# A change to a kernel

A Trainium2 kernel in Tile. Each change is traced through the code before it is run; then its result is given, and at the end why.

## The inputs

From the reference program:

~~~python
D_MODEL = 1024
BATCH = 1
SEQ = 256
DEPTH = 1
DEC_BATCH = 1
DEC_SEQ = 512
PAST_LEN = 128
HEAD_DIM = 64
N_HEADS_A = D_MODEL // (2 * HEAD_DIM)
N_HEADS_B = D_MODEL // (2 * HEAD_DIM)
N_KV_B = 2
GQA_GROUP = N_HEADS_B // N_KV_B
WIDTH_A = N_HEADS_A * HEAD_DIM
WIDTH_B = N_HEADS_B * HEAD_DIM
MIX_WIDTH = WIDTH_A + WIDTH_B
KV_WIDTH_B = N_KV_B * HEAD_DIM
IN_COLS = 3 * WIDTH_A + WIDTH_B + 2 * KV_WIDTH_B
DILATED_BRANCHES = ((128, 1), (512, 4), (2048, 16))
WINDOW_B = 128
BLOCK_B = 128
ROPE_THETA = 500000.0
ROPE_DIM = HEAD_DIM // 4
D_FF = 4 * D_MODEL
EPS = 1e-6
NEG_BIG = -1e30
kernel_name = "hymba_dilated_swa_encoder"
_drawn_inputs = setup_inputs
def setup_inputs(seed: int = 0) -> dict:
    key = jax.random.key(seed)
    ks = jax.random.split(key, 16)
    f32 = jnp.float32
    def gain(k, n):
        return 1.0 + 0.01 * jax.random.normal(k, (DEPTH, n), f32)
    return {
        "x_prompt": jax.random.normal(ks[0], (BATCH, SEQ, D_MODEL), f32),
        "x_sample": jax.random.normal(ks[1], (DEC_BATCH, DEC_SEQ, D_MODEL), f32),
        "norm_attn": gain(ks[2], D_MODEL),
        "w_in": jax.random.normal(ks[3], (DEPTH, D_MODEL, IN_COLS), f32) * D_MODEL ** -0.5,
        "q_norm_a": gain(ks[4], HEAD_DIM),
        "k_norm_a": gain(ks[5], HEAD_DIM),
        "q_norm_b": gain(ks[6], HEAD_DIM),
        "k_norm_b": gain(ks[7], HEAD_DIM),
        "sink_b": 0.5 * jax.random.normal(ks[8], (DEPTH, N_HEADS_B), f32),
        "out_norm_a": gain(ks[9], WIDTH_A),
        "out_norm_b": gain(ks[10], WIDTH_B),
        "w_o": jax.random.normal(ks[11], (DEPTH, MIX_WIDTH, D_MODEL), f32) * MIX_WIDTH ** -0.5,
        "norm_mlp": gain(ks[12], D_MODEL),
        "w_up": jax.random.normal(ks[13], (DEPTH, D_MODEL, D_FF), f32) * D_MODEL ** -0.5,
        "w_down": jax.random.normal(ks[14], (DEPTH, D_FF, D_MODEL), f32) * D_FF ** -0.5,
    }
def setup_inputs(seed=0):
    import zlib
    import numpy as np
    out = dict(_drawn_inputs(seed))
    spreads = {}
    factors = {'norm_attn': 4.259,
     'q_norm_a': 8.0,
     'k_norm_a': 8.0,
     'q_norm_b': 8.0,
     'k_norm_b': 8.0,
     'sink_b': 8.0,
     'out_norm_a': 8.0,
     'out_norm_b': 8.0,
     'norm_mlp': 7.547}
    for name, (base, spread) in spreads.items():
        noise = np.random.default_rng([zlib.crc32(name.encode()), seed]).standard_normal(out[name].shape)
        drawn = base * np.exp(spread * noise) if base else spread * noise
        out[name] = __import__('jax').numpy.asarray(drawn.astype(out[name].dtype))
    for name, factor in factors.items():
        out[name] = (out[name] * factor).astype(out[name].dtype)
    return out
~~~

## The kernel

This version passes the check below. Lines that stand in the diff are not repeated here, as marked.

~~~python
from contextlib import ExitStack
import concourse.bass as bass
import concourse.tile as tile
from concourse import mybir
from concourse._compat import with_exitstack
from concourse.masks import make_identity
F32 = mybir.dt.float32
F32R = mybir.dt.float32r
AF = mybir.ActivationFunctionType
ALU = mybir.AluOpType
AX = mybir.AxisListType
P = 128
D = 1024
HD = 64
NF = 32
FC = 4
EPS = 1e-6
# ... lines 18 to 24 stand in the diff
    sb = ctx.enter_context(tc.tile_pool(name="sb", bufs=1))
    ps = ctx.enter_context(tc.tile_pool(name="ps", bufs=1, space=bass.MemoryType.PSUM))
    def heap(shape, dt, name):
        return sb.tile(shape, dt, tag="heap", name=name, bufs=NHEAP)
    def acc(name):
        return ps.tile([P, 512], F32, tag="acc", name=name, bufs=4)
    def att(name):
        return ps.tile([P, 512], F32, tag="att", name=name, bufs=4)
    ident = sb.tile([P, P], F32, name="ident")
    make_identity(nc, ident)
# ... lines 35 to 47 stand in the diff
    def load_w(src, shape, name):
        with tc.high_priority(offset=600):
            raw = sb.tile(shape, F32, tag="raw", name=name + "r", bufs=3)
            hi = sb.tile(shape, F32R, tag="whi", name=name + "h", bufs=NW)
            lo = sb.tile(shape, F32R, tag="wlo", name=name + "l", bufs=NW)
# ... lines 53 to 68 stand in the diff
        nc.tensor.matmul(out, xh, wl, start=False, stop=False)
        nc.tensor.matmul(out, xl, wh, start=False, stop=stop)
    junk_n = [0]
    def junk(w=512):
# ... lines 73 to 79 stand in the diff
    def load_x(b):
        b.xT = []
        per = 1024 // b.n
        for u in range(8 // per):
# ... lines 84 to 123 stand in the diff
        sq = junk()[:, :w]
        nc.scalar.activation(sq, pt[:, :w], AF.Square, scale=rxt)
        sm = sb.tile([P, 3, 8], F32, tag="sm3", name=name + "s", bufs=4)
        nc.vector.reduce_sum(sm[:, 0, :nh], sq.rearrange("p (h d) -> p h d", d=HD), axis=AX.X)
        rsqrt_mean(sm[:, 2, :nh], sm[:, 0, :nh], HD, sm[:, 1, :nh])
        nc.gpsimd.tensor_scalar(sm[:, 0, :nh], sm[:, 2, :nh], rxt, None, op0=ALU.mult)
        qn = sb.tile([P, 8, HD], F32, tag="t2", name=name, bufs=NT2)
        nc.vector.tensor_mul(qn[:, :nh], pt[:, :w].rearrange("p (h d) -> p h d", d=HD),
                             sm[:, 0, :nh, None].to_broadcast([P, nh, HD]))
        return qn
    def rope(t, qn, parts, name):
        tmp = sb.tile([P, 2, 8, 16], F32, tag="rp", name=name, bufs=2)
        for h0, nh, g in parts:
            hs = slice(h0, h0 + nh)
            for i, tab in ((0, T1), (1, T2)):
                nc.gpsimd.tensor_tensor(tmp[:, i, hs], qn[:, hs, 0:16],
                                        tab[:, t, g, None, :].to_broadcast([P, nh, 16]), op=ALU.mult)
        h0, h1 = parts[0][0], parts[-1][0] + parts[-1][1]
        hs = slice(h0, h1)
        nc.gpsimd.tensor_sub(qn[:, hs, 0:8], tmp[:, 0, hs, 0:8], tmp[:, 1, hs, 8:16])
        nc.gpsimd.tensor_add(qn[:, hs, 8:16], tmp[:, 0, hs, 8:16], tmp[:, 1, hs, 0:8])
    def to_T(qn, npair, name):
        pt = att(name)
        for i in range(npair):
            nc.tensor.transpose(pt[:, i * P:(i + 1) * P],
                                qn[:, 2 * i:2 * i + 2].rearrange("p h d -> p (h d)"), ident)
        return pt
    def gained(hi, lo, src, g):
        nc.scalar.activation(hi, src, AF.Copy, scale=gv[:, g:g + 1])
        nc.vector.scalar_tensor_tensor(lo, src, gv[:, g:g + 1], hi.bitcast(F32),
                                       op0=ALU.mult, op1=ALU.subtract)
    def hilo(b, name):
        if b is P_:
            t = heap([P, 2, 2, b.n], F32R, name)
            return t[:, 0], t[:, 1]
        return [heap([P, 2, b.n], F32R, name + x) for x in "hl"]
    def evac_qkA(b, half):
        q = hilo(b, f"qA{b.nm}{half}")
        k = hilo(b, f"kA{b.nm}{half}")
# ... lines 163 to 282 stand in the diff
        if grp == 1:
            e = sb.tile([P, 4, 8], F32, tag="sink", name=f"e{b.nm}", bufs=1)
            nc.vector.tensor_sub(e[:, :b.nt], NM[:, ts, hs],
                                 nsink[:, None, :].to_broadcast([P, b.nt, 8]))
            nc.scalar.activation(e[:, :b.nt], e[:, :b.nt], AF.Exp)
            nc.vector.tensor_add(LS[:, ts, hs], LS[:, ts, hs], e[:, :b.nt])
        nc.vector.reciprocal(LS[:, ts, hs], LS[:, ts, hs])
        sm = sb.tile([P, 3, 4], F32, tag="smo", name=f"smo{b.nm}{grp}", bufs=2)
        for t in range(b.nt):
            o = b.o[grp][:, t]
            o3 = o.rearrange("p (h d) -> p h d", d=HD)
            nc.vector.tensor_mul(o3, o3, LS[:, b.t0 + t, hs, None].to_broadcast([P, 8, HD]))
            nc.scalar.activation(junk(), o, AF.Square, accum_out=sm[:, 0, t:t + 1])
# ... lines 296 to 308 stand in the diff
            h = sb.tile([P, b.nt, 512], F32, tag="o" + b.nm, name=f"h{b.nm}{n}", bufs=2)
            nc.sync.dma_start(
# ... lines 311 to 323 stand in the diff
        per = 1024 // b.n
        b.hn = [[heap([P, per, b.n], F32R, f"hn{b.nm}{u}{x}") for x in "hl"] for u in range(8 // per)]
        sm = sb.tile([P, 4, 4], F32, tag="smh", name=f"smh{b.nm}", bufs=2)
        for t in range(b.nt):
            for n in range(2):
# ... lines 329 to 383 stand in the diff
            hi = heap([P, D], F32R, f"wd{f}h")
            lo = heap([P, D], F32R, f"wd{f}l")
# ... lines 386 to 397 stand in the diff
    T1 = sb.tile([P, 4, 4, 16], F32, name="T1")
    T2 = sb.tile([P, 4, 4, 16], F32, name="T2")
    MA = sb.tile([P, 896], F32, name="MA")
    MB = sb.tile([P, 384], F32, name="MB")
    nsink = sb.tile([P, 8], F32, name="nsink")
    NM = sb.tile([P, 6, 16], F32, name="NM")
# ... lines 404 to 461 stand in the diff
    f = np.float32
    c = np.ascontiguousarray
    xs, xp = np.asarray(x_sample)[0], np.asarray(x_prompt)[0]
    w = np.asarray(w_in)[0]
    ar = {"x": np.concatenate([xs, xp], 0)}
    ar["xTs"] = c(xs.T.reshape(4, 2, P, 512).transpose(0, 2, 1, 3))
    ar["xTp"] = c(xp.T.reshape(2, 4, P, 256).transpose(0, 2, 1, 3))
    qa, ka, va = w[:, 0:512], w[:, 512:1024], w[:, 1024:1536]
    qb, kb, vb = w[:, 1536:2048], w[:, 2048:2176], w[:, 2176:2304]
    qb = qb.reshape(D, 2, 4, HD).transpose(0, 2, 1, 3).reshape(D, 512)
    cols = [np.concatenate([qa[:, :256], ka[:, :256]], 1), va,
            np.concatenate([qa[:, 256:], ka[:, 256:]], 1), qb]
    for i, m in enumerate(cols):
        ar[f"w_in{i}"] = c(m.reshape(4, 2, P, 512).transpose(0, 2, 1, 3))
    ar["w_in4"] = c(np.concatenate([kb, vb], 1).reshape(2, 4, P, 256).transpose(0, 2, 1, 3))
    ar["w_o"] = c(np.asarray(w_o)[0].reshape(4, 2, P, 2, 512).transpose(3, 0, 2, 1, 4))
    ar["w_up"] = c(np.asarray(w_up)[0].reshape(8, P, NF, P).transpose(2, 1, 0, 3))
    ar["w_down"] = c(np.asarray(w_down)[0])
    ar["gat"] = c(np.asarray(norm_attn)[0].reshape(8, P).T)
    ar["gqk"] = np.stack([np.asarray(g)[0] for g in (q_norm_a, k_norm_a, q_norm_b, k_norm_b)])
    ar["go"] = np.concatenate([np.asarray(out_norm_a)[0], np.asarray(out_norm_b)[0]])[None]
    ar["gm"] = np.asarray(norm_mlp)
    ar["sink"] = np.asarray(sink_b)
    inv = f(500000.0) ** (-np.arange(8, dtype=f) * f(2.0) / f(16))
    ang = np.arange(512, dtype=f)[:, None] * inv[None, :]
    cs = np.stack([np.cos(ang), np.sin(ang)]).astype(f)
    ar["rope"] = c(np.concatenate([cs, cs], -1).reshape(2, 4, P, 16).transpose(2, 0, 1, 3))
    d = np.arange(896)[None, :] - 384 - np.arange(P)[:, None]
    ad = np.abs(d)
    n = (ad <= 64) + 1 * ((d % 4 == 0) & (ad <= 256)) + 1 * (d % 16 == 0)
    ar["mA"] = np.where(n > 0, -np.log(np.maximum(n, 1)), BIG).astype(f)
    d = np.arange(384)[None, :] - P - np.arange(P)[:, None]
    ar["mB"] = np.where(np.abs(d) <= 128, 0.0, BIG).astype(f)
    return ar
def kernel(**inputs):
    import numpy as np
    import concourse.bacc as bacc
    from concourse.bass_utils import run_bass_kernel_spmd
    nc = bacc.Bacc("TRN2", target_bir_lowering=False, num_devices=1)
    arrays = _layouts(**inputs)
    aps = {n: nc.dram_tensor(n, v.shape, mybir.dt.from_np(v.dtype), kind="ExternalInput").ap()
           for n, v in arrays.items()}
    for n, s in (("yp", 256), ("ys", 512)):
        aps[n] = nc.dram_tensor(n, (s, D), F32, kind="ExternalOutput").ap()
    with tile.TileContext(nc) as tc:
        tile_encoder(tc, aps)
    r = run_bass_kernel_spmd(nc, [arrays], core_ids=[0])
    return tuple(r.results[0][n][None] for n in ("yp", "ys"))
~~~

## The check

Each version is built for the chip and then run in the instruction-level simulator with its race detector on. The run must end, and the outputs must be finite and agree with the reference within bounds. A version can fail by a data race, a semaphore race, a deadlock, NaN or inf, wrong values, a read of memory that it has not written, or a refusal by the build. The simulator fills memory that was never written with NaN and refuses most reads of bytes that still belong to an earlier tile. Tile gives a tile its slot at its first write; tiles of one tag take their slots in the order in which the code first writes them, while other ready work may be reordered; a deadlock over slots is found when the kernel is built. The race detector takes semaphore waits and drains, with what follows from them, as order. Queue order serves between TensorE's matmuls and transposes, except in the row-tile case below; on another engine it does not order a compute instruction's write after an earlier compute instruction's read, whatever the distance. It also counts as data races, when nothing orders them, two engines on one PSUM bank and 32-partition quadrant, reads included; two matmuls from different row tiles of one tiling mode into one bank and quadrant; and two Pool instructions in which different Q7 cores both read or both write the same 16 partitions, the cores being counted from each operand's start partition. A wait on an engine's compute instruction covers its earlier compute instructions. Most reads of SBUF or PSUM bytes last written under another tensor's name are refused, padding included.

## Change 1, to the kernel above

~~~diff
--- before.py
+++ after.py
@@ -18,7 +18,11 @@
 BIG = 1e30
 NHEAP = 28
 NW = 3
-NT2 = 8
+NPR = 4
+LAT = 8.0
+MM, TR = 0.216, 0.109
+RATIO = 1.4, 1.4, 0.65, 1.1
+NT2 = 4
 @with_exitstack
 def tile_encoder(ctx: ExitStack, tc: tile.TileContext, a):
     nc = tc.nc
@@ -35,13 +39,43 @@
     mhalf = sb.tile([P, 8], F32, name="mhalf")
     nc.gpsimd.memset(mhalf, -0.5)
     rx = sb.tile([P, 6], F32, name="rx")
-    sx = sb.tile([P, 6], F32, name="sx")
+    ones = sb.tile([P, 1], F32, name="ones")
+    nc.gpsimd.memset(ones, 1.0)
     gat = sb.tile([P, 8], F32, name="gat")
     nc.sync.dma_start(gat, a["gat"])
     def rsqrt_mean(out, ss, n, tmp):
         w = ss.shape[-1]
         nc.vector.tensor_scalar(tmp, ss, 1.0 / n, EPS, op0=ALU.mult, op1=ALU.add)
         nc.gpsimd.tensor_tensor(out, tmp, mhalf[:, :w], op=ALU.pow)
+    clk = [0.0]
+    later = []
+    def tick(c):
+        clk[0] += c
+        while later and later[0][0] <= clk[0]:
+            later.pop(0)[1]()
+    def defer(dt, f):
+        later.append((clk[0] + dt, f))
+    def flush():
+        while later:
+            later.pop(0)[1]()
+    def run(s):
+        for c in s:
+            tick(c)
+    def pace(main, fill, ratio):
+        f = 0.0
+        for c in main:
+            tick(c)
+            f += c * ratio
+            while f > 0:
+                d = next(fill, 0)
+                if not d:
+                    break
+                tick(d)
+                f -= d
+    def until(fill, done):
+        while not done():
+            c = next(fill)
+            tick(c if c else 1.0)
     def split(raw, hi, lo):
         nc.scalar.activation(hi, raw, AF.Copy)
         nc.vector.tensor_sub(lo, raw, hi.bitcast(F32))
@@ -53,16 +87,25 @@
             nc.sync.dma_start(raw, src)
             split(raw, hi, lo)
         return hi, lo
-    def load_xT(src, k0, nk, n, name):
+    def load_xT(b, u, nk, n):
+        name = f"xT{b.nm}{u}"
         raw = sb.tile([P, nk, n], F32, tag="raw", name=name + "r", bufs=3)
         hi = heap([P, nk, n], F32R, name + "h")
         lo = heap([P, nk, n], F32R, name + "l")
-        nc.sync.dma_start(raw, src)
+        nc.sync.dma_start(raw, a["xT" + b.nm][u])
         for j in range(nk):
-            g = gat[:, k0 + j:k0 + j + 1]
+            k = u * nk + j
+            g = gat[:, k:k + 1]
             nc.scalar.activation(hi[:, j], raw[:, j], AF.Copy, scale=g)
             nc.vector.scalar_tensor_tensor(lo[:, j], raw[:, j], g, hi[:, j].bitcast(F32),
                                            op0=ALU.mult, op1=ALU.subtract)
+        if u == 0:
+            b.xq = heap([P, nk, n], F32, name + "q")
+            nc.scalar.activation(b.xq, raw, AF.Square)
+        else:
+            sq = heap([P, nk, n], F32, name + "q")
+            nc.scalar.activation(sq, raw, AF.Square)
+            nc.gpsimd.tensor_add(b.xq, b.xq, sq)
         return hi, lo
     def mm3(out, xh, xl, wh, wl, start, stop):
         nc.tensor.matmul(out, xh, wh, start=start, stop=False)
@@ -73,7 +116,8 @@
         junk_n[0] += 1
         return sb.tile([P, w], F32, tag="t2", name=f"junk{junk_n[0]}", bufs=NT2)
     class Batch:
-        pass
+        def __init__(self):
+            self.done = set()
     S_, P_ = Batch(), Batch()
     S_.n, S_.t0, S_.nt, S_.nm = 512, 0, 4, "s"
     P_.n, P_.t0, P_.nt, P_.nm = 256, 4, 2, "p"
@@ -84,40 +128,48 @@
             b.xT.append(None)
     def xT_unit(b, u):
         per = 1024 // b.n
-        src = a["xT" + b.nm][u]
-        b.xT[u] = load_xT(src, u * per, per, b.n, f"xT{b.nm}{u}")
+        b.xT[u] = load_xT(b, u, per, b.n)
     def xT_slice(b, k, t):
         per = 1024 // b.n
         h, l = b.xT[k // per]
         j = k % per
         return h[:, j, t * P:(t + 1) * P], l[:, j, t * P:(t + 1) * P]
     def x_stats(b):
+        per = 1024 // b.n
+        pt = att(f"xs{b.nm}")
         for t in range(b.nt):
-            raw = sb.tile([P, D], F32, tag="raw", name=f"xn{b.nm}{t}", bufs=3)
-            nc.sync.dma_start(raw, a["x"][(b.t0 + t) * P:(b.t0 + t + 1) * P, :])
-            nc.scalar.activation(raw, raw, AF.Square, accum_out=sx[:, b.t0 + t:b.t0 + t + 1])
-        s = slice(b.t0, b.t0 + b.nt)
-        tmp = sb.tile([P, 6], F32, tag="sm", name=f"rxt{b.nm}", bufs=4)
-        rsqrt_mean(rx[:, s], sx[:, s], D, tmp[:, :b.nt])
+            for j in range(per):
+                nc.tensor.matmul(pt[:, t:t + 1], b.xq[:, j, t * P:(t + 1) * P], ones,
+                                 start=(t == 0 and j == 0), stop=(t == b.nt - 1 and j == per - 1),
+                                 skip_group_check=True)
+        tmp = sb.tile([P, 4], F32, tag="sm", name=f"rxt{b.nm}", bufs=2)
+        nc.vector.tensor_scalar(tmp[:, :b.nt], pt[:, :b.nt], 1.0 / D, EPS, op0=ALU.mult, op1=ALU.add)
+        nc.gpsimd.tensor_tensor(rx[:, b.t0:b.t0 + b.nt], tmp[:, :b.nt], mhalf[:, :b.nt], op=ALU.pow)
     def project(b, c, width, evac, first=False):
         nk = 1024 // width
-        pts = [acc(f"pj{b.nm}{c}_{t}") for t in range(b.nt)]
+        per = 1024 // b.n
+        pts = None
         for u in range(8 // nk):
             if first:
-                per = 1024 // b.n
                 for v in range(u * nk // per, ((u + 1) * nk - 1) // per + 1):
                     if b.xT[v] is None:
                         xT_unit(b, v)
             wh, wl = load_w(a[f"w_in{c}"][u], [P, nk, width], f"wi{b.nm}{c}_{u}")
-            if first and u == 3:
-                x_stats(b)
+            if pts is None:
+                pts = [acc(f"pj{b.nm}{c}_{t}") for t in range(b.nt)]
             for t in range(b.nt):
                 for j in range(nk):
                     k = u * nk + j
                     xh, xl = xT_slice(b, k, t)
                     mm3(pts[t][:, :width], xh, xl, wh[:, j], wl[:, j], k == 0, k == 7)
+                yield 3 * nk * MM * width / 512
+        if first:
+            x_stats(b)
         for t in range(b.nt):
-            evac(t, pts[t])
+            f = evac(t, pts[t])
+            if f:
+                defer(LAT + 2 * t, f)
+        b.done.add(c)
     def head_norm(b, t, pt, nh, name):
         rxt = rx[:, b.t0 + t:b.t0 + t + 1]
         w = nh * HD
@@ -163,120 +215,183 @@
         def evac(t, pt):
             qn = head_norm(b, t, pt, 8, f"qn{b.nm}{half}_{t}")
             rope(t, qn, ((0, 4, 0), (4, 4, 1)), f"rp{b.nm}{half}_{t}")
-            pT = to_T(qn, 4, f"qT{b.nm}{half}_{t}").rearrange("p (i n) -> p i n", i=4)
-            ts = slice(t * P, (t + 1) * P)
-            gained(q[0][:, :, ts], q[1][:, :, ts], pT[:, 0:2], 0)
-            gained(k[0][:, :, ts], k[1][:, :, ts], pT[:, 2:4], 1)
+            def rest():
+                pT = to_T(qn, 4, f"qT{b.nm}{half}_{t}").rearrange("p (i n) -> p i n", i=4)
+                ts = slice(t * P, (t + 1) * P)
+                gained(q[0][:, :, ts], q[1][:, :, ts], pT[:, 0:2], 0)
+                gained(k[0][:, :, ts], k[1][:, :, ts], pT[:, 2:4], 1)
+            return rest
         return q, k, evac
-    def evac_v(b, name, nh, tag):
+    def v_split(b, t, pt, vt):
+        rxt = rx[:, b.t0 + t:b.t0 + t + 1]
+        src = pt.rearrange("p (h d) -> p h d", d=HD)
+        nc.scalar.activation(vt[:, :, 0], src, AF.Copy, scale=rxt)
+        nc.vector.scalar_tensor_tensor(vt[:, :, 1], src, rxt, vt[:, :, 0].bitcast(F32),
+                                       op0=ALU.mult, op1=ALU.subtract)
+    def evac_v(b):
         v = []
         def evac(t, pt):
-            rxt = rx[:, b.t0 + t:b.t0 + t + 1]
-            if tag is None:
-                vt = heap([P, nh, 2, HD], F32R, f"{name}{t}")
-            else:
-                vt = sb.tile([P, nh, 2, HD], F32R, tag=tag, name=f"{name}{t}", bufs=4)
-            v.append(vt)
-            src = pt.rearrange("p (h d) -> p h d", d=HD)
-            nc.scalar.activation(vt[:, :, 0], src, AF.Copy, scale=rxt)
-            nc.vector.scalar_tensor_tensor(vt[:, :, 1], src, rxt, vt[:, :, 0].bitcast(F32),
-                                           op0=ALU.mult, op1=ALU.subtract)
+            v.append(heap([P, 8, 2, HD], F32R, f"vA{b.nm}{t}"))
+            v_split(b, t, pt, v[t])
         return v, evac
     def evac_qB(b):
         q = [hilo(b, f"qB{b.nm}{i}") for i in range(2)]
         def evac(t, pt):
             qn = head_norm(b, t, pt, 8, f"qnB{b.nm}_{t}")
             rope(t, qn, ((0, 8, 2),), f"rpB{b.nm}_{t}")
-            pT = to_T(qn, 4, f"qTB{b.nm}_{t}").rearrange("p (i n) -> p i n", i=4)
-            ts = slice(t * P, (t + 1) * P)
-            for i in range(2):
-                gained(q[i][0][:, :, ts], q[i][1][:, :, ts], pT[:, 2 * i:2 * i + 2], 2)
+            def rest():
+                pT = to_T(qn, 4, f"qTB{b.nm}_{t}").rearrange("p (i n) -> p i n", i=4)
+                ts = slice(t * P, (t + 1) * P)
+                for i in range(2):
+                    gained(q[i][0][:, :, ts], q[i][1][:, :, ts], pT[:, 2 * i:2 * i + 2], 2)
+            return rest
         return q, evac
     def evac_kvB(b):
-        kk = heap([P, 2, b.n], F32R, f"kB{b.nm}")
-        k = (kk[:, 0], kk[:, 1])
-        v, ev = evac_v(b, f"vB{b.nm}", 2, "vB")
+        kk = heap([P, 1024], F32R, f"kB{b.nm}")
+        vv = kk[:, 512:] if b is P_ else heap([P, 1024], F32R, f"vB{b.nm}")
+        k = (kk[:, 0:b.n], kk[:, b.n:2 * b.n])
+        v = [vv[:, 256 * t:256 * t + 256].rearrange("p (h x d) -> p h x d", h=2, x=2) for t in range(b.nt)]
         def evac(t, pt):
             qn = head_norm(b, t, pt, 2, f"knB{b.nm}_{t}")
             rope(t, qn, ((0, 2, 3),), f"rkB{b.nm}_{t}")
-            pT = to_T(qn, 1, f"kTB{b.nm}_{t}")
-            ts = slice(t * P, (t + 1) * P)
-            gained(k[0][:, ts], k[1][:, ts], pT[:, 0:P], 3)
-            ev(t, pt[:, P:2 * P])
+            v_split(b, t, pt[:, P:2 * P], v[t])
+            def rest():
+                pT = to_T(qn, 1, f"kTB{b.nm}_{t}")
+                ts = slice(t * P, (t + 1) * P)
+                gained(k[0][:, ts], k[1][:, ts], pT[:, 0:P], 3)
+            return rest
         return k, v, evac
-    def attend(b, pair, q, k, v, heads, kt, mask, col, sink):
-        nm = f"{b.nm}{pair}"
-        for g in range(b.nt // 2):
-            qts = (2 * g, 2 * g + 1)
-            lo_k = min(kt(qt)[0] for qt in qts)
-            hi_k = max(kt(qt)[1] for qt in qts)
-            PT = [[heap_pt(f"PT{nm}_{g}{j}{x}") for x in "hl"] for j in range(2)]
-            for qt in qts:
-                k0, k1 = kt(qt)
-                w = (k1 - k0) * P
-                sc = [att(f"sc{nm}_{qt}{j}") for j in range(2)]
-                for x, y in ((0, 0), (0, 1), (1, 0)):
-                    for j in range(2):
-                        pr = slice(j * HD, (j + 1) * HD)
-                        nc.tensor.matmul(sc[j][:, :w], q[x][pr, qt * P:(qt + 1) * P],
-                                         k[y][pr, k0 * P:k1 * P], start=(x + y == 0), stop=(x == 1))
+    def attend(b, groups):
+        small = b is P_
+        steps = [(G, i) for G in groups for i in range(2)]
+        state = {}
+        def scores(G, i):
+            nm, q, k, v, heads, g, kt, mask, col, sink = G
+            qt = 2 * g + i
+            k0, k1 = kt(qt)
+            w = (k1 - k0) * P
+            sc = [att(f"sc{nm}_{qt}{j}") for j in range(2)]
+            for x, y in ((0, 0), (0, 1), (1, 0)):
                 for j in range(2):
-                    h = heads[j]
-                    tt = sb.tile([P, 512], F32, tag="t2", name=f"pr{nm}_{qt}{j}", bufs=NT2)
-                    nm_ap = NM[:, b.t0 + qt, h:h + 1]
-                    nc.vector.tensor_tensor_reduce(
-                        tt[:, :w], sc[j][:, :w], mask(qt, k0, w), scale=1.0,
-                        scalar=BIG if sink is None else sink[:, h - 8:h - 7],
-                        op0=ALU.add, op1=ALU.min, accum_out=nm_ap)
-                    nc.scalar.activation(tt[:, :w], tt[:, :w], AF.Exp, bias=nm_ap, scale=-1.0,
-                                         accum_out=LS[:, b.t0 + qt, h:h + 1])
+                    pr = slice(j * HD, (j + 1) * HD)
+                    nc.tensor.matmul(sc[j][:, :w], q[x][pr, qt * P:(qt + 1) * P],
+                                     k[y][pr, k0 * P:k1 * P], start=(x + y == 0), stop=(x == 1))
+            tts = []
+            for j in range(2):
+                h = heads[j]
+                tt = sb.tile([P, 512], F32, tag="prob", name=f"pr{nm}_{qt}{j}", bufs=NPR)
+                nm_ap = NM[:, b.t0 + qt, h:h + 1]
+                nc.vector.tensor_tensor_reduce(
+                    tt[:, :w], sc[j][:, :w], mask(qt, k0, w), scale=1.0,
+                    scalar=BIG if sink is None else sink[:, h - 8:h - 7],
+                    op0=ALU.add, op1=ALU.min, accum_out=nm_ap)
+                nc.scalar.activation(tt[:, :w], tt[:, :w], AF.Exp, bias=nm_ap, scale=-1.0,
+                                     accum_out=LS[:, b.t0 + qt, h:h + 1])
+                tts.append(tt)
+            state[id(G), i] = tts
+            return 6 * MM * w / 512
+        def probs_T(G, i):
+            nm, q, k, v, heads, g, kt, mask, col, sink = G
+            qt = 2 * g + i
+            k0, k1 = kt(qt)
+            w = (k1 - k0) * P
+            lo_k = min(kt(2 * g)[0], kt(2 * g + 1)[0])
+            if i == 0:
+                if small:
+                    both = [heap([P, 2, 2, 256], F32R, f"PT{nm}_{g}{x}") for x in "hl"]
+                    PT = [[x[:, j] for x in both] for j in range(2)]
+                else:
+                    both = None
+                    PT = [[heap([P, 4, 256], F32R, f"PT{nm}_{g}{j}{x}") for x in "hl"] for j in range(2)]
+                state[id(G)] = PT, both
+            PT, both = state[id(G)]
+            tts = state[id(G), i]
+            qs = slice(i * P, (i + 1) * P)
+            ks = slice(k0 - lo_k, k1 - lo_k)
+            if small:
+                pt = att(f"pt{nm}_{qt}")
+                for j in range(2):
+                    for kb in range(2):
+                        nc.tensor.transpose(pt[:, (2 * j + kb) * P:(2 * j + kb + 1) * P],
+                                            tts[j][:, kb * P:(kb + 1) * P], ident)
+                src = pt.rearrange("p (i n) -> p i n", n=P)
+                hi, lo = (x.rearrange("p j k q -> p (j k) q")[:, :, qs] for x in both)
+                nc.scalar.activation(hi, src, AF.Copy)
+                nc.vector.tensor_sub(lo, src, hi.bitcast(F32))
+            else:
+                for j in range(2):
                     pt = att(f"pt{nm}_{qt}{j}")
-                    for i in range(k1 - k0):
-                        nc.tensor.transpose(pt[:, i * P:(i + 1) * P], tt[:, i * P:(i + 1) * P], ident)
+                    for n in range(k1 - k0):
+                        nc.tensor.transpose(pt[:, n * P:(n + 1) * P], tts[j][:, n * P:(n + 1) * P], ident)
                     src = pt[:, :w].rearrange("p (i n) -> p i n", n=P)
-                    qs = slice((qt - qts[0]) * P, (qt - qts[0] + 1) * P)
-                    ks = slice(k0 - lo_k, k1 - lo_k)
                     nc.scalar.activation(PT[j][0][:, ks, qs], src, AF.Copy)
                     nc.vector.tensor_sub(PT[j][1][:, ks, qs], src, PT[j][0][:, ks, qs].bitcast(F32))
+            return 2 * (k1 - k0) * TR
+        def values(G):
+            nm, q, k, v, heads, g, kt, mask, col, sink = G
+            PT, _ = state[id(G)]
+            lo_k = min(kt(2 * g)[0], kt(2 * g + 1)[0])
+            hi_k = max(kt(2 * g)[1], kt(2 * g + 1)[1])
             po = att(f"po{nm}_{g}")
             first = True
             for j in range(2):
                 for kb in range(lo_k, hi_k):
-                    use = [qt for qt in qts if kt(qt)[0] <= kb < kt(qt)[1]]
-                    q0, q1 = (use[0] - qts[0]) * P, (use[-1] - qts[0] + 1) * P
+                    use = [i for i in range(2) if kt(2 * g + i)[0] <= kb < kt(2 * g + i)[1]]
+                    q0, q1 = use[0] * P, (use[-1] + 1) * P
                     for x in range(2):
                         nc.tensor.matmul(po[:, 256 * j + q0:256 * j + q1], v(kb, j),
                                          PT[j][x][:, kb - lo_k, q0:q1], start=first,
                                          stop=(j == 1 and kb == hi_k - 1 and x == 1),
                                          skip_group_check=True)
                         first = False
-            oT = sb.tile([P, 512], F32, tag="t2", name=f"oT{nm}_{g}", bufs=NT2)
+            oT = sb.tile([P, 512], F32, tag="oT", name=f"oT{nm}_{g}", bufs=2)
             nc.scalar.activation(oT, po, AF.Copy)
+            state[id(G), "o"] = oT
+            return 4 * (hi_k - lo_k) * TR
+        def outs(G):
+            nm, q, k, v, heads, g, kt, mask, col, sink = G
+            oT = state[id(G), "o"]
             pb = att(f"pb{nm}_{g}")
             for i in range(4):
                 nc.tensor.transpose(pb[:, i * P:(i + 1) * P], oT[:, i * P:(i + 1) * P], ident)
             for j in range(2):
                 hc = col(heads[j])
                 nc.vector.reduce_sum(
-                    b.o[heads[j] // 8][:, qts[0]:qts[0] + 2, hc * HD:(hc + 1) * HD],
+                    b.o[heads[j] // 8][:, 2 * g:2 * g + 2, hc * HD:(hc + 1) * HD],
                     pb[:, 256 * j:256 * j + 256].rearrange("p (t x d) -> p t d x", t=2, x=2), axis=AX.X)
-    def heap_pt(name):
-        return heap([P, 4, 256], F32R, name)
-    def attend_A(b, half, q, k, v):
+            return 4 * TR
+        yield scores(*steps[0])
+        for n, (G, i) in enumerate(steps):
+            c = 0
+            if n + 1 < len(steps):
+                c += scores(*steps[n + 1])
+                yield c
+                c = 0
+            c += probs_T(G, i)
+            if i == 0 and n >= 2:
+                c += values(steps[n - 1][0])
+            if i == 1 and n >= 3:
+                c += outs(steps[n - 2][0])
+            yield c
+        yield values(groups[-1])
+        yield outs(groups[-1])
+    def groups_A(b, half, q, k, v):
         for pr in range(2):
             h0 = 4 * half + 2 * pr
-            attend(b, f"A{h0}", (q[0][:, pr], q[1][:, pr]), (k[0][:, pr], k[1][:, pr]),
-                   lambda kb, j, h0=h0: v[kb][:, h0 + j].rearrange("p x d -> p (x d)"),
-                   (h0, h0 + 1), lambda qt: (0, b.nt),
-                   lambda qt, k0, w: MA[:, 384 - P * qt:384 - P * qt + w], lambda h: h, None)
-    def attend_B(b, q, k, v):
+            for g in range(b.nt // 2):
+                yield (f"{b.nm}A{h0}", (q[0][:, pr], q[1][:, pr]), (k[0][:, pr], k[1][:, pr]),
+                       lambda kb, j, h0=h0: v[kb][:, h0 + j].rearrange("p x d -> p (x d)"),
+                       (h0, h0 + 1), g, lambda qt: (0, b.nt),
+                       lambda qt, k0, w: MA[:, 384 - P * qt:384 - P * qt + w], lambda h: h, None)
+    def groups_B(b, q, k, v):
         for pr in range(4):
             qq = q[pr // 2]
-            attend(b, f"B{pr}", (qq[0][:, pr % 2], qq[1][:, pr % 2]), k,
-                   lambda kb, j: v[kb][:, j].rearrange("p x d -> p (x d)"),
-                   (8 + pr, 12 + pr), lambda qt: (max(0, qt - 1), min(b.nt, qt + 2)),
-                   lambda qt, k0, w: MB[:, (k0 - qt + 1) * P:(k0 - qt + 1) * P + w],
-                   lambda h: h - 8, nsink)
+            for g in range(b.nt // 2):
+                yield (f"{b.nm}B{pr}", (qq[0][:, pr % 2], qq[1][:, pr % 2]), k,
+                       lambda kb, j: v[kb][:, j].rearrange("p x d -> p (x d)"),
+                       (8 + pr, 12 + pr), g, lambda qt: (max(0, qt - 1), min(b.nt, qt + 2)),
+                       lambda qt, k0, w: MB[:, (k0 - qt + 1) * P:(k0 - qt + 1) * P + w],
+                       lambda h: h - 8, nsink)
     def mix_norm(b, grp):
         ts = slice(b.t0, b.t0 + b.nt)
         hs = slice(8 * grp, 8 * grp + 8)
@@ -296,13 +411,16 @@
             rsqrt_mean(sm[:, 2, t:t + 1], sm[:, 0, t:t + 1], 512, sm[:, 1, t:t + 1])
             nc.vector.scalar_tensor_tensor(o, o, sm[:, 2, t:t + 1], go[:, 512 * grp:512 * grp + 512],
                                            op0=ALU.mult, op1=ALU.mult)
-            pt = att(f"mx{b.nm}{grp}{t}")
-            for i in range(4):
-                nc.tensor.transpose(pt[:, i * P:(i + 1) * P], o[:, i * P:(i + 1) * P], ident)
-            src = pt.rearrange("p (i n) -> p i n", n=P)
-            ks = slice(4 * grp, 4 * grp + 4)
-            nc.scalar.activation(b.mx[t][0][:, ks], src, AF.Copy)
-            nc.vector.tensor_sub(b.mx[t][1][:, ks], src, b.mx[t][0][:, ks].bitcast(F32))
+    def mix_T(b, grp, t):
+        o = b.o[grp][:, t]
+        m = heap([P, 2, 4, P], F32R, f"mx{b.nm}{grp}{t}")
+        b.mx[t, grp] = m
+        pt = att(f"mx{b.nm}{grp}{t}")
+        for i in range(4):
+            nc.tensor.transpose(pt[:, i * P:(i + 1) * P], o[:, i * P:(i + 1) * P], ident)
+        src = pt.rearrange("p (i n) -> p i n", n=P)
+        nc.scalar.activation(m[:, 0], src, AF.Copy)
+        nc.vector.tensor_sub(m[:, 1], src, m[:, 0].bitcast(F32))
     def out_proj(b):
         b.h = []
         for n in range(2):
@@ -311,13 +429,17 @@
                 h, a["x"][b.t0 * P:(b.t0 + b.nt) * P, n * 512:(n + 1) * 512].rearrange("(t p) d -> p t d", p=P))
             b.h.append(h)
         for n in range(2):
-            pts = [acc(f"wo{b.nm}{n}_{t}") for t in range(b.nt)]
+            pts = None
             for u in range(4):
                 wh, wl = load_w(a["w_o"][n, u], [P, 2, 512], f"wo{b.nm}{n}_{u}")
+                if pts is None:
+                    pts = [acc(f"wo{b.nm}{n}_{t}") for t in range(b.nt)]
                 for t in range(b.nt):
                     for j in range(2):
                         k = 2 * u + j
-                        mm3(pts[t], b.mx[t][0][:, k], b.mx[t][1][:, k], wh[:, j], wl[:, j], k == 0, k == 7)
+                        m = b.mx[t, k // 4]
+                        mm3(pts[t], m[:, 0, k % 4], m[:, 1, k % 4], wh[:, j], wl[:, j], k == 0, k == 7)
+                    yield 6 * MM
             for t in range(b.nt):
                 nc.vector.tensor_add(b.h[n][:, t], b.h[n][:, t], pts[t])
     def mlp_norm(b):
@@ -329,55 +451,73 @@
                 nc.scalar.activation(junk(), b.h[n][:, t], AF.Square, accum_out=sm[:, n, t:t + 1])
             nc.gpsimd.tensor_add(sm[:, 2, t:t + 1], sm[:, 0, t:t + 1], sm[:, 1, t:t + 1])
             rsqrt_mean(sm[:, 2, t:t + 1], sm[:, 2, t:t + 1], D, sm[:, 3, t:t + 1])
-            ts = slice(t * P, (t + 1) * P)
             for n in range(2):
                 hs = sb.tile([P, 512], F32, tag="t2", name=f"hs{b.nm}{t}{n}", bufs=NT2)
                 nc.vector.scalar_tensor_tensor(hs, b.h[n][:, t], sm[:, 2, t:t + 1],
                                                gm[:, 512 * n:512 * n + 512], op0=ALU.mult, op1=ALU.mult)
-                pt = att(f"hT{b.nm}{t}{n}")
-                for i in range(4):
-                    nc.tensor.transpose(pt[:, i * P:(i + 1) * P], hs[:, i * P:(i + 1) * P], ident)
-                for c in range(4 // per):
-                    src = pt[:, c * per * P:(c + 1) * per * P].rearrange("p (i n) -> p i n", n=P)
-                    hi, lo = b.hn[n * 4 // per + c]
-                    nc.scalar.activation(hi[:, :, ts], src, AF.Copy)
-                    nc.vector.tensor_sub(lo[:, :, ts], src, hi[:, :, ts].bitcast(F32))
-    def mlp():
-        for c in range(NF // FC):
-            us = [[heap([P, 2, 512], F32R, f"us{c}{i}{x}") for x in "hl"] for i in range(FC // 2)]
-            up = [heap([P, FC, 256], F32R, f"up{c}{x}") for x in "hl"]
-            for i in range(FC):
-                f = c * FC + i
-                wh, wl = load_w(a["w_up"][f], [P, 8, P], f"wu{f}")
-                for b in (S_, P_):
-                    per = 1024 // b.n
-                    pt = acc(f"u{f}{b.nm}")
-                    o = pt[:, :b.n]
-                    for k in range(8):
-                        hi, lo = (x[:, k % per] for x in b.hn[k // per])
-                        nc.tensor.matmul(o, wh[:, k], hi, start=(k == 0), stop=False)
-                        nc.tensor.matmul(o, wh[:, k], lo, start=False, stop=False)
-                        nc.tensor.matmul(o, wl[:, k], hi, start=False, stop=(k == 7))
-                    r = sb.tile([P, 512], F32, tag="t2", name=f"r{f}{b.nm}", bufs=NT2)[:, :b.n]
-                    r2 = sb.tile([P, 512], F32, tag="t2", name=f"q{f}{b.nm}", bufs=NT2)[:, :b.n]
-                    uh, ul = (us[i // 2][x][:, i % 2] if b is S_ else up[x][:, i] for x in range(2))
-                    nc.scalar.activation(r, o, AF.Relu)
-                    nc.scalar.activation(uh, r, AF.Square)
-                    nc.vector.tensor_mul(r2, r, r)
-                    nc.vector.tensor_sub(ul, r2, uh.bitcast(F32))
-            wd = [load_wd(c * FC + i) for i in range(FC)]
-            for b in (S_, P_):
-                for t in range(b.nt):
-                    ts = slice(t * P, (t + 1) * P)
-                    for n in range(2):
-                        pt = acc(f"y{c}{b.nm}{t}{n}")
-                        ns = slice(n * 512, (n + 1) * 512)
-                        for i in range(FC):
-                            uh, ul = (us[i // 2][x][:, i % 2, ts] if b is S_ else up[x][:, i, ts] for x in range(2))
-                            mm3(pt, uh, ul, wd[i][0][:, ns], wd[i][1][:, ns], i == 0, i == FC - 1)
-                        nc.vector.tensor_add(b.h[n][:, t], b.h[n][:, t], pt)
-                        if c == NF // FC - 1:
-                            nc.sync.dma_start(a["y" + b.nm][t * P:(t + 1) * P, ns], b.h[n][:, t])
+                defer(LAT + t, lambda t=t, n=n, hs=hs: mlp_T(b, t, n, hs))
+    def mlp_T(b, t, n, hs):
+        per = 1024 // b.n
+        ts = slice(t * P, (t + 1) * P)
+        pt = att(f"hT{b.nm}{t}{n}")
+        for i in range(4):
+            nc.tensor.transpose(pt[:, i * P:(i + 1) * P], hs[:, i * P:(i + 1) * P], ident)
+        for c in range(4 // per):
+            src = pt[:, c * per * P:(c + 1) * per * P].rearrange("p (i n) -> p i n", n=P)
+            hi, lo = b.hn[n * 4 // per + c]
+            nc.scalar.activation(hi[:, :, ts], src, AF.Copy)
+            nc.vector.tensor_sub(lo[:, :, ts], src, hi[:, :, ts].bitcast(F32))
+    def up(b, f, w, u):
+        per = 1024 // b.n
+        wh, wl = w
+        pt = acc(f"u{f}{b.nm}")
+        o = pt[:, :b.n]
+        for k in range(8):
+            hi, lo = (x[:, k % per] for x in b.hn[k // per])
+            nc.tensor.matmul(o, wh[:, k], hi, start=(k == 0), stop=False)
+            nc.tensor.matmul(o, wh[:, k], lo, start=False, stop=False)
+            nc.tensor.matmul(o, wl[:, k], hi, start=False, stop=(k == 7))
+        r = sb.tile([P, 512], F32, tag="prob", name=f"r{f}{b.nm}", bufs=NPR)[:, :b.n]
+        r2 = sb.tile([P, 512], F32, tag="t2", name=f"q{f}{b.nm}", bufs=NT2)[:, :b.n]
+        nc.scalar.activation(r, o, AF.Relu)
+        nc.scalar.activation(u[0], r, AF.Square)
+        nc.vector.tensor_mul(r2, r, r)
+        nc.vector.tensor_sub(u[1], r2, u[0].bitcast(F32))
+        return 24 * MM * b.n / 512
+    def chunk_tiles(c):
+        us = [[heap([P, 2, 512], F32R, f"us{c}{i}{x}") for x in "hl"] for i in range(FC // 2)]
+        up = [heap([P, FC, 256], F32R, f"up{c}{x}") for x in "hl"]
+        return {S_: [[us[i // 2][x][:, i % 2] for x in range(2)] for i in range(FC)],
+                P_: [[up[x][:, i] for x in range(2)] for i in range(FC)]}
+    def mlp_up(c, u, bs, ws=None):
+        for i in range(FC):
+            f = c * FC + i
+            w = ws[i] if ws else load_w(a["w_up"][f], [P, 8, P], f"wu{f}")
+            for b in bs:
+                yield up(b, f, w, u[b][i])
+    def mlp_down(c, u):
+        wd = [load_wd(c * FC + i) for i in range(FC)]
+        for b in (S_, P_):
+            for t in range(b.nt):
+                ts = slice(t * P, (t + 1) * P)
+                for n in range(2):
+                    pt = acc(f"y{c}{b.nm}{t}{n}")
+                    ns = slice(n * 512, (n + 1) * 512)
+                    for i in range(FC):
+                        uh, ul = (x[:, ts] for x in u[b][i])
+                        mm3(pt, uh, ul, wd[i][0][:, ns], wd[i][1][:, ns], i == 0, i == FC - 1)
+                    nc.vector.tensor_add(b.h[n][:, t], b.h[n][:, t], pt)
+                    if c == NF // FC - 1:
+                        nc.sync.dma_start(a["y" + b.nm][t * P:(t + 1) * P, ns], b.h[n][:, t])
+                    yield 3 * FC * MM
+    def load_wh(f):
+        with tc.high_priority(offset=300):
+            raw = sb.tile([P, 8, P], F32, tag="raw", name=f"wu{f}r", bufs=3)
+            hi = heap([P, 8, P], F32R, f"wu{f}h")
+            lo = heap([P, 8, P], F32R, f"wu{f}l")
+            nc.sync.dma_start(raw, a["w_up"][f])
+            split(raw, hi, lo)
+        return hi, lo
     def load_wd(f):
         with tc.high_priority(offset=300):
             raw = sb.tile([P, D], F32, tag="raw", name=f"wd{f}r", bufs=3)
@@ -386,12 +526,6 @@
             nc.sync.dma_start(raw, a["w_down"][f * P:(f + 1) * P, :])
             split(raw, hi, lo)
         return hi, lo
-    def start_batch(b):
-        load_x(b)
-        b.q0, b.k0, ev0 = evac_qkA(b, 0)
-        b.vA, evv = evac_v(b, f"vA{b.nm}", 8, None)
-        return ev0, evv
-    ev0, evv = start_batch(S_)
     gv = sb.tile([P, 4], F32, name="gv")
     gb = sb.tile([P, 4, 16], F32, name="gb")
     cc = sb.tile([P, 2, 4, 16], F32, name="cc")
@@ -404,58 +538,100 @@
     LS = sb.tile([P, 6, 16], F32, name="LS")
     def tables():
         for j in range(2):
-            nc.gpsimd.dma_start(gv[j * HD:(j + 1) * HD], a["gqk"].rearrange("g d -> d g"))
+            nc.sync.dma_start(gv[j * HD:(j + 1) * HD], a["gqk"].rearrange("g d -> d g"))
         for j in range(2):
             nc.gpsimd.memset(gv[j * HD:j * HD + 16], 1.0)
         for g in (0, 2):
             nc.vector.tensor_scalar(gv[:, g:g + 1], gv[:, g:g + 1], -(HD ** -0.5), None, op0=ALU.mult)
-        nc.gpsimd.dma_start(gb, a["gqk"][None, :, 0:16].to_broadcast([P, 4, 16]))
-        nc.gpsimd.dma_start(cc, a["rope"])
+        nc.sync.dma_start(gb, a["gqk"][None, :, 0:16].to_broadcast([P, 4, 16]))
+        nc.sync.dma_start(cc, a["rope"])
         for i, T in ((0, T1), (1, T2)):
             for t in range(4):
                 nc.vector.tensor_mul(T[:, t], gb, cc[:, i, t, None, :].to_broadcast([P, 4, 16]))
-        nc.gpsimd.dma_start(MA, a["mA"])
-        nc.gpsimd.dma_start(MB, a["mB"])
-        nc.gpsimd.dma_start(nsink, a["sink"].to_broadcast([P, 8]))
+        nc.sync.dma_start(MA, a["mA"])
+        nc.sync.dma_start(MB, a["mB"])
+        nc.sync.dma_start(nsink, a["sink"].to_broadcast([P, 8]))
         nc.vector.tensor_scalar(nsink, nsink, -1.0, None, op0=ALU.mult)
-    tables()
-    def qkv(b, ev0, evv, then):
+    def qkv(b):
+        b.xT = [None] * (b.n * 8 // 1024)
         b.o = [sb.tile([P, b.nt, 512], F32, tag="o" + b.nm, name=f"o{b.nm}{i}", bufs=2) for i in range(2)]
-        project(b, 0, 512, ev0, first=True)
-        project(b, 1, 512, evv)
-        then(0)
-        b.q1, b.k1, ev1 = evac_qkA(b, 1)
-        project(b, 2, 512, ev1)
-        then(1)
-        b.qB, evq = evac_qB(b)
-        project(b, 3, 512, evq)
-        b.kB, b.vB, evk = evac_kvB(b)
-        project(b, 4, 256, evk)
-        then(2)
-    def attention(b, i):
-        if i == 2:
-            attend_B(b, b.qB, b.kB, b.vB)
-        else:
-            attend_A(b, i, *((b.q1, b.k1) if i else (b.q0, b.k0)), b.vA)
-    def mix(b):
-        b.mx = [[heap([P, 8, P], F32R, f"mx{b.nm}{t}{x}") for x in "hl"] for t in range(b.nt)]
-        mix_norm(b, 0)
-        mix_norm(b, 1)
+        b.mx = {}
+        q0, k0, ev0 = evac_qkA(b, 0)
+        yield from project(b, 0, 512, ev0, first=True)
+        if b is S_:
+            tables()
+        b.vA, evv = evac_v(b)
+        yield from project(b, 1, 512, evv)
+        b.A0 = list(groups_A(b, 0, q0, k0, b.vA))
+        q1, k1, ev1 = evac_qkA(b, 1)
+        yield from project(b, 2, 512, ev1)
+        b.A1 = list(groups_A(b, 1, q1, k1, b.vA))
+        qB, evq = evac_qB(b)
+        yield from project(b, 3, 512, evq)
+        kB, vB, evk = evac_kvB(b)
+        yield from project(b, 4, 256, evk)
+        b.B = list(groups_B(b, qB, kB, vB))
+    def wait():
+        mark = later[-1] if later else None
+        while mark is not None and mark in later:
+            yield 0
+    def fills():
+        yield from qkv(S_)
+        yield from qkv(P_)
+    fill = fills()
+    until(fill, lambda: 1 in S_.done)
+    flush()
+    pace(attend(S_, S_.A0), fill, RATIO[0])
+    until(fill, lambda: 2 in S_.done)
+    flush()
+    pace(attend(S_, S_.A1), fill, RATIO[1])
+    until(fill, lambda: 4 in S_.done)
+    flush()
     go = heap([P, D], F32, "go")
-    nc.gpsimd.dma_start(go, a["go"].to_broadcast([P, D]))
-    qkv(S_, ev0, evv, lambda i: attention(S_, i))
-    qkv(P_, *start_batch(P_), lambda i: None)
-    mix(S_)
-    for i in range(3):
-        attention(P_, i)
-    mix(P_)
-    out_proj(S_)
+    nc.sync.dma_start(go, a["go"].to_broadcast([P, D]))
+    mix_norm(S_, 0)
+    pace(attend(S_, S_.B), fill, RATIO[2])
+    until(fill, lambda: 4 in P_.done)
+    mix_norm(S_, 1)
+    for grp in range(2):
+        for t in range(4):
+            defer(LAT * grp + 2 * t, lambda grp=grp, t=t: mix_T(S_, grp, t))
     gm = heap([P, D], F32, "gm")
-    nc.gpsimd.dma_start(gm, a["gm"].to_broadcast([P, D]))
-    mlp_norm(S_)
-    out_proj(P_)
+    def fills2():
+        yield from wait()
+        yield from out_proj(S_)
+        nc.sync.dma_start(gm, a["gm"].to_broadcast([P, D]))
+        mlp_norm(S_)
+        yield from wait()
+        yield from mlp_up(0, u0, (S_,), w0)
+    fill = fills2()
+    pace(attend(P_, P_.A0), fill, RATIO[3])
+    pace(attend(P_, P_.A1), fill, RATIO[3])
+    mix_norm(P_, 0)
+    pace(attend(P_, P_.B), fill, RATIO[3])
+    mix_norm(P_, 1)
+    for grp in range(2):
+        for t in range(2):
+            defer(LAT * grp + 2 * t, lambda grp=grp, t=t: mix_T(P_, grp, t))
+    w0 = [load_wh(f) for f in range(FC)]
+    u0 = chunk_tiles(0)
+    n = 0
+    for c in fill:
+        tick(c if c else 1.0)
+        n += c
+        if c and not later:
+            break
+    run(out_proj(P_))
     mlp_norm(P_)
-    mlp()
+    for c in fill:
+        tick(c if c else 1.0)
+    flush()
+    run(mlp_up(0, u0, (P_,), w0))
+    run(mlp_down(0, u0))
+    for c in range(1, NF // FC):
+        u = chunk_tiles(c)
+        run(mlp_up(c, u, (S_, P_)))
+        run(mlp_down(c, u))
 def _layouts(x_prompt, x_sample, norm_attn, w_in, q_norm_a, k_norm_a, q_norm_b, k_norm_b,
              sink_b, out_norm_a, out_norm_b, w_o, norm_mlp, w_up, w_down):
     import numpy as np
~~~

### Trace

**Step 1. The diff in order.**
- Constants: `NT2` goes 8 to 4; `NPR`, `LAT`, `RATIO`, `MM`, `TR` are new.
- `sx` gives way to `ones`; host-side helpers `tick`, `defer`, `flush`, `pace`, `until` are added.
- `load_xT` gains squares in heap tiles (`b.xq`, `sq`).
- `x_stats` uses matmuls against `ones` into an `att` bank and writes `rx`.
- `project` becomes a generator; evac may return a deferred function.
- `evac_qkA`, `evac_qB`, `evac_kvB` defer `to_T` and `gained`; B's k and v move to heap tiles.
- `attend` becomes a software-pipelined generator with tags "prob" and "oT"; `mix_T`, `mlp_T` are deferred.
- `mlp` is split; `load_wh` puts four weight pairs in the heap.
- `tables()` uses sync DMAs and moves inside `qkv`; the tail is driven by `fill`.

**Step 2. x_stats.** For S_, `per` is 2 and `b.xq` is [P,2,512], the sum over four units. The matmul takes lhsT [128,128], rhs `ones` [128,1] and out `pt[:, t:t+1]`. `start` is set only for t=0, j=0. By the Trainium skill's PSUM page, first_mm clears bits over the whole bank and quadrants, and a later matmul overwrites where the bit is clear. Column t=1 at j=0 overwrites and at j=1 adds. The squares come from unscaled `raw`, as the old statistic did. `ones` is written by memset beforehand. `rx` is written before the evacs read it. This place is sound.

**Step 3. kvB layout.** S_: `kk[:, 0:512]` and `kk[:, 512:1024]`, with `vv` separate, 4 × 256 = 1024. P_: k takes 0:256 and 256:512, v takes 512:1024 in two pieces of 256. Nothing overlaps.

**Step 4. Can `until` run off the end of `fill`?** `c = next(fill)` has no default, and P_'s `done.add(4)` is followed by the generator's end, so StopIteration would escape if `until` made that last call. Yields cost 1.296 each: S_ has 16 for each of projects 0–3 and 8 for project 4; P_ has 8 × 4 + 4 = 36.
- The first `until` stops at the first yield of project 2, leaving 15 + 16 before project 4.
- A0's main cost is 8 × 1.296 + 8 × 0.872 + 4 × 1.744 + 4 × 0.436 = 26.064. Times 1.4 this is 36.49, which takes 29 yields; 2 are left in project 3.
- A1 takes 29 more: 2 + 8 in S_, 19 in P_, leaving 17.
- B costs 12.96 + 8.72 + 10.464 + 3.488 = 35.632. Times 0.65 this is 23.16. After 17 yields (22.03) f is still 1.13, so an 18th `next(fill, 0)` exhausts the generator and adds 4 to P_.done.

The `until` then makes no call. The margin is narrow, but it closes.

**Step 5. Are `w0` and `u0` bound before fills2 uses them?** The P_ attends cost 6.95 + 6.95 + 13.9 = 27.8, times 1.1 = 30.6. `out_proj(S_)` alone holds 32 × 1.296 = 41.5. So `mlp_up` is not reached before `w0 = [load_wh(f) ...]`. The bridging loop breaks once `later` empties, about 10 units on, with `w0` already bound.

**Step 6. Deferred order.** `later` is a FIFO. P_'s half-0 rests are due at +8 and +10, and project 1 costs 10.37. Its half-1 rests pass during project 3. The qB rests run during S_'s B, and the kvB rests sit ahead of the `mix_T` entries and run during A0 or A1, before B. `wait()` marks the last `mix_T`, so `b.mx` is filled before `out_proj` indexes it.

**Step 7. Who writes `T1` and `T2` before the first reader?** The tables were written by `tables()` called before any `qkv`. Now `qkv` reads:
`yield from project(b, 0, 512, ev0, first=True)` and only then `if b is S_: tables()`.

The end of `project` runs `f = evac(t, pts[t])` for every t before it returns. In `evac_qkA` the immediate part is
`qn = head_norm(...)` and `rope(t, qn, ((0, 4, 0), (4, 4, 1)), ...)`. Only `rest`, with `to_T` and `gained`, is deferred.

`rope` issues `nc.gpsimd.tensor_tensor(tmp[:, i, hs], qn[:, hs, 0:16], tab[:, t, g, None, :]...)` with tab = T1, then T2.

By hand, for S_ project 0: after u=3, t=3 the generator resumes, runs `x_stats`, then evac(0), whose rope reads T1[:, 0, 0] and T2[:, 0, 0]. evac(1), evac(2) and evac(3) read T1[:, 1..3]. Eight table reads per half-pair set are traced before `tables()` traces its first write `nc.vector.tensor_mul(T[:, t], ...)`.

**Step 8. Could anything else have written them or reorder this?** The only printed writer of T1 and T2 is `tables()`, called only at that place; `T1 = sb.tile(...)` writes nothing. Dependencies follow the traced access order, so the later tensor_mul is at most a write after these reads and cannot feed them. The tags are unique, so no earlier tile supplies data either. The reads meet memory never written under T1 or T2.

The reads of `gv` differ. `gained` lies inside `rest`, deferred by at least 8, so it is traced after `tables()`. Only rope is caught. For later projects, and for P_, the tables exist.

**Step 9. Remaining places, briefly.** Heap use during S_'s A0: xT 8, q0/k0 4, vA 4, q1/k1 4 and PT up to 8, together 28, exactly `NHEAP`. Near the end of A1 demand may pass 28 while two PT groups overlap. Then the ACT copy into the new PT waits for `values` of the old group, and those matmuls need only an `att` slot for po and no new PT, so no cycle is visible. Moving the DMAs to sync casts nothing, and every destination is SBUF. In `up`, `r` uses "prob" and `r2` uses "t2", each written before it is read.

**Step 10. Weighing.** The reads of T1/T2 in Step 7 are certain on every schedule and come early, at the first Q/K evacuation. A heap deadlock is only a weak possibility. A builder might refuse a tile read before its first write, or the NaN fill might surface instead, but the underlying fault is the read of unwritten memory. The forecast is a failure through an uninitialised read of the rope tables.

Verdict before the run: it reads memory that it has not written, or goes out of bounds (chance of passing: 4 in 100).

### Result

The version deadlocked.

~~~text
DeadlockException: Deadlock detected!
Tile wop0_0_3951 (needed by I-3953, InstMatmult from kernel.py::111) is waiting for a slot of tag 'acc' of pool 'ps' (bufs=4); all of that tag's slots are held by wos1_0_3897, wos1_1_3898, wos1_2_3899, wos1_3_3900.
Tile wop0_3h_4002 (needed by I-4005, InstActivation from kernel.py::80) is waiting for a slot of tag 'whi' of pool 'sb' (bufs=3); all of that tag's slots are held by wop0_0h_3946, wop0_1h_3966, wop0_2h_3984.
Tile wop1_2r_4059 (needed by I-4062, InstDMACopy from kernel.py::87) is waiting for a slot of tag 'raw' of pool 'sb' (bufs=3); all of that tag's slots are held by wop0_3r_4001, wop1_0r_4021, wop1_1r_4041.
If the tiles on a line above must be live at the same time, raise bufs= for their tag or give some of them another tag.
  line 682, in kernel: with tile.TileContext(nc) as tc:
~~~

## Trying a fix

Line one: wop0_0, `out_proj(P_)`'s first accumulator, lacks an acc slot; wos1_0 to wos1_3 hold all four. `f` is local to `pace`, so credit gathered during `wait()` is lost; the B pace takes 12 yields, and the bridging loop 8 until `later` empties. The added `if c and not later: break` thus leaves `out_proj(S_)` at yield 20 of 32, one weight unit into n=1. The remaining wos1 weights and adds are traced after wop's, which fill raw and whi (lines two, three). Required: S_ finished, P_'s four `mx` tiles present. Gating the break keeps `out_proj(P_)` over S_'s delayed transposes; more acc buffers would leave the weight queue crossed. Step 7's early T1/T2 reads are separate; `tables()` must precede the first evacuation.

~~~diff
--- before.py
+++ after.py
@@ -166,4 +166,6 @@
         if first:
             x_stats(b)
+            if b is S_:
+                tables()
         for t in range(b.nt):
             f = evac(t, pts[t])
@@ -443,4 +445,5 @@
             for t in range(b.nt):
                 nc.vector.tensor_add(b.h[n][:, t], b.h[n][:, t], pts[t])
+        b.done.add(5)
     def mlp_norm(b):
         per = 1024 // b.n
@@ -559,6 +562,4 @@
         q0, k0, ev0 = evac_qkA(b, 0)
         yield from project(b, 0, 512, ev0, first=True)
-        if b is S_:
-            tables()
         b.vA, evv = evac_v(b)
         yield from project(b, 1, 512, evv)
@@ -620,5 +621,5 @@
         tick(c if c else 1.0)
         n += c
-        if c and not later:
+        if 5 in S_.done and len(P_.mx) == 4:
             break
     run(out_proj(P_))
~~~

All wos1 matmuls and adds now precede wop0, so acc, whi and raw drain in code order. S_'s `mlp_T` calls fall inside `out_proj(P_)`: heap holds 4 mx, 8 weights, gm and 8 hn, 21 of 28; the later peak is about 26. Four t2 slots serve eight hs tiles, yet their transposes wait only on att. T1 and T2 are written before rope. A race or value fault hidden by the build stop remains the main risk. Chance of passing: 66 in 100.

The patched version passed the check.

The build now orders every instruction and the check's outputs agree; the patched version was not run on a chip. The patch cures the deadlock by finishing `out_proj(S_)` before `out_proj(P_)` begins. It gives up S_'s last 12 projection units as fill after P_'s projection, and `mlp_norm(S_)` moves ahead with them; the rest of the change stays. Moving `tables()` was not tested alone, so its need rests on the code. The try's objection to more `acc` buffers does not hold: by the code, two more slots would let wop0 run and free its weights, and the remaining wos1 weights would follow in order. Room rules them out, since four `acc` and four `att` tiles of one bank each already fill the eight PSUM banks.

## Why change 1 failed

Tiles of one tag take slots in written order, as the check states. A suspended generator keeps its slots while its closing reads are untraced, so another user that needs more than the free slots must wait for those reads. Here those reads needed weights that come after the waiting user's own in the order of `raw` and `whi`, which closed the cycle. Earlier, each `out_proj` was a plain call that traced its additions before returning. For the tables, a read traced before the only writer gets no data from it; before the change, `tables()` was called ahead of `qkv`.

On a chip. The build stops while the instructions are being ordered, so no program exists and nothing reaches a chip.

The trace in hindsight. The forecast named the wrong failure, and Step 5 is where it slipped. It saw that `out_proj(S_)` was unfinished and that the bridging loop breaks about 10 units on, but asked only whether `w0` was bound. It did not ask what the suspended generator holds when `run(out_proj(P_))` begins. Its 30.6 units of fill also ignored that `wait()` yields 0 through A0 and A1, whose unused credit is lost.

Step 7 describes a second fault by the code: `rope` reads `T1` and `T2` before `tables()` is traced. The build stopped first, so its effect was not run alone. The patched version lacks it, because `tables()` now follows `x_stats(b)` and precedes the evacs. Step 10, in ranking it first, overlooked that a slot deadlock is found during the build, before the simulator reads anything; Steps 9 and 10 also looked for such a deadlock in the heap alone, not in `acc`.

Step 1 also says that B's k moves to a heap tile, but `kk` was a heap tile before the change; only v moves.

To carry over. When code is turned into generators that hold pool tiles across yields, work out where each is suspended when another user of the same tag starts, and compare the slots held with `bufs`.
